# A change to a kernel

A Trainium2 kernel in raw Bass. Each change is traced through the code before it is run; then its result is given, and at the end why.

## The inputs

From the reference program:

~~~python
D_MODEL = 2048
BATCH = 1
SEQ = 256
DEPTH = 2
HEAD_DIM = 128
N_HEADS = D_MODEL // HEAD_DIM
D_MIX = N_HEADS * HEAD_DIM
FOX_HEADS = N_HEADS // 2
NSA_HEADS = N_HEADS - FOX_HEADS
NSA_KV_HEADS = 2
NSA_GROUP = NSA_HEADS // NSA_KV_HEADS
CMP_BLOCK = 32
CMP_STRIDE = 16
SEL_BLOCK = 64
SEL_TOPK = 16
WINDOW = 512
Q_BLOCK = 128
SEL_Q_CHUNK = 16
D_FF = 5632
CONV_WIDTH = 3
ROPE_THETA = 10000.0
FORGET_BIAS_INIT = 3.0
FORCE_BONUS = 1000.0
NEG_INF = -1e30
TINY = 1e-30
EPS = 1e-6
D_IN = 3 * FOX_HEADS * HEAD_DIM + FOX_HEADS + NSA_HEADS * HEAD_DIM + 6 * NSA_KV_HEADS * HEAD_DIM + 3 * NSA_HEADS
kernel_name = "hymba_fox_nsa_convffn_adaln"
_drawn_inputs = setup_inputs
def setup_inputs(seed: int = 0) -> dict:
    key = jax.random.key(seed)
    ks = jax.random.split(key, 20)
    f32 = jnp.float32
    nrm = lambda k, shape, sc: jax.random.normal(k, shape, f32) * sc
    L, D, HD = DEPTH, D_MODEL, HEAD_DIM
    return {
        "x": nrm(ks[0], (BATCH, SEQ, D), 1.0),
        "c": nrm(ks[1], (BATCH, D), 1.0),
        "attn_norm_g": 1.0 + nrm(ks[2], (L, D), 0.01),
        "ffn_norm_g": 1.0 + nrm(ks[3], (L, D), 0.01),
        "w_ada": nrm(ks[4], (L, D, 6 * D), 0.5 * D ** -0.5),
        "b_ada": nrm(ks[5], (L, 6 * D), 0.01),
        "w_in": nrm(ks[6], (L, D, D_IN), D ** -0.5),
        "b_fgate": FORGET_BIAS_INIT + nrm(ks[7], (L, FOX_HEADS), 0.5),
        "cmp_pos_k": nrm(ks[8], (L, CMP_BLOCK, HD), 0.02),
        "cmp_pos_v": nrm(ks[9], (L, CMP_BLOCK, HD), 0.02),
        "w_cmp1_k": nrm(ks[10], (L, CMP_BLOCK * HD, HD), (CMP_BLOCK * HD) ** -0.5),
        "w_cmp2_k": nrm(ks[11], (L, HD, HD), HD ** -0.5),
        "w_cmp1_v": nrm(ks[12], (L, CMP_BLOCK * HD, HD), (CMP_BLOCK * HD) ** -0.5),
        "w_cmp2_v": nrm(ks[13], (L, HD, HD), HD ** -0.5),
        "w_out": nrm(ks[14], (L, D_MIX, D), D_MIX ** -0.5),
        "w_up": nrm(ks[15], (L, D, 2 * D_FF), D ** -0.5),
        "conv_w": nrm(ks[16], (L, CONV_WIDTH, 2 * D_FF), CONV_WIDTH ** -0.5),
        "conv_b": nrm(ks[17], (L, 2 * D_FF), 0.01),
        "w_down": nrm(ks[18], (L, D_FF, D), D_FF ** -0.5),
        "final_norm_g": 1.0 + nrm(ks[19], (D,), 0.01),
    }
def setup_inputs(seed=0):
    import zlib
    import numpy as np
    out = dict(_drawn_inputs(seed))
    spreads = {}
    factors = {'attn_norm_g': 8.0,
     'ffn_norm_g': 8.0,
     'b_ada': 3.967,
     'cmp_pos_k': 8.0,
     'cmp_pos_v': 30.48,
     'conv_b': 8.0,
     'final_norm_g': 34.213}
    for name, (base, spread) in spreads.items():
        noise = np.random.default_rng([zlib.crc32(name.encode()), seed]).standard_normal(out[name].shape)
        drawn = base * np.exp(spread * noise) if base else spread * noise
        out[name] = __import__('jax').numpy.asarray(drawn.astype(out[name].dtype))
    for name, factor in factors.items():
        out[name] = (out[name] * factor).astype(out[name].dtype)
    return out
~~~

## The kernel

This version passes the check below. Parts that the changes do not touch are left out, as marked.

~~~python
from contextlib import ExitStack
import numpy as np
import concourse.bass as bass
from concourse import mybir
ALU = mybir.AluOpType
ACT = mybir.ActivationFunctionType
AX = mybir.AxisListType
F32 = mybir.dt.float32
F32R = mybir.dt.float32r
P = 128
D = 2048
T = 256
TB = T // P
KT = D // P
DEPTH = 2
HD = 128
FOX = 8
NSA = 8
KV = 2
GROUP = NSA // KV
FF = 5632
FT = FF // P
# ... lines 23 to 26 left out
NC = (T - CB) // CS + 1
SCALE = 1.0 / float(np.sqrt(HD))
ROOT = float(np.sqrt(HD))
EPS = 1e-6
NEG = -1e30
TINY = 1e-30
ZQ, ZK, ZV = 0, FOX, 2 * FOX
ZNQ = 3 * FOX
# ... lines 35 to 40 stand in the diff
V_GA, V_GF, V_BA = 0, KT, 2 * KT
V_CW = V_BA + 6 * KT
V_CB = V_CW + 2 * FT * 3
V_BF = V_CB + 2 * FT
V_L = V_BF + FOX
V_FIN = DEPTH * V_L
V_C = V_FIN + KT
V_N = V_C + KT
M_SHA, M_SCA, M_GA, M_SHF, M_SCF, M_GF = (KT * n for n in range(6))
C_ID = 0
C_NEG = C_ID + P
C_TRI = C_NEG + P
# ... lines 53 to 56 left out
C_SEL = C_C01 + TB * 16
C_N = C_SEL + FOX
# ... lines 59 to 79 left out
class Phase:
    def __init__(self, name, layer, iters, items, groups=0, ktiles=(), src=None, first_chunk=0):
        self.name, self.layer, self.iters, self.items = name, layer, iters, items
# ... lines 83 to 102 stand in the diff
        nonlocal chunk
        x = Phase(name, layer, iters, items, first_chunk=chunk, **k)
        chunk += x.chunks * iters
        ph.append(x)
    for l in range(DEPTH):
# ... lines 108 to 132 stand in the diff
        body(start)
    elif end > start:
        with eng.Fori(start, end) as i:
            body(i)
class Chain:
    def __init__(self, eng, sem):
        self.eng, self.sem, self.base, self.k, self.i, self.per = eng, sem, 0, 0, None, 0
    def __call__(self, ins):
        ins.then_inc(self.sem, 1)
        self.k += 1
        at = self.base + self.k if self.i is None else self.i * self.per + (self.base + self.k)
        self.eng.wait_ge(self.sem, at)
    def loop(self, start, end, per, body):
        self.base, self.k = self.base + self.k, 0
        def one(i):
            self.i, self.per, self.k = i, per, 0
            self.base -= start * per
            body(i)
            self.base += start * per
            assert self.k == per, (self.k, per)
        repeat(self.eng, start, end, one)
        self.i, self.k = None, 0
        self.base += per * (end - start)
def trunk(nc, xT, par, pos, consts, w_ada, w_in, w_cmp1_k, w_cmp1_v, w_cmp2_k, w_cmp2_v,
# ... lines 157 to 167 stand in the diff
    with ExitStack() as ctx:
        at = [(nc.sbuf_base + 31) // 32 * 32]
        def place(name, shape, dt=F32, offset=None):
            size = int(np.prod(shape[1:])) * 4
            if offset is None:
                offset = at[0]
                at[0] += (size + 31) // 32 * 32
            return nc.alloc_sbuf_tensor_at(name, shape, dt, offset=offset)
        def end_of(offset, shape):
            return offset + (int(np.prod(shape[1:])) * 4 + 31) // 32 * 32
        x_sb = place("x_sb", [P, KT, T])
        hb = place("hb", [P, KT, 2 * T], F32R)
        whi = place("whi", [P, HSLOTS, 4, 512], F32R)
        ring = at[0]
        raw = place("raw", [P, SLOTS, 4, 512])
        wlo = place("wlo", [P, SLOTS, 4, 512], F32R, offset=ring)
        par_sb = place("par_sb", [P, V_N])
        mod = place("mod", [P, DEPTH, 6 * KT])
        ones = place("ones", [P, P])
# ... lines 187 to 205 stand in the diff
        assert arena_end <= nc.sbuf_usable_end, (arena_end, nc.sbuf_usable_end)
        cur = [arena]
        def inside(name, shape, dt=F32):
            t = place(name, shape, dt, offset=cur[0])
            cur[0] = end_of(cur[0], shape)
            assert cur[0] <= arena_end, name
# ... lines 212 to 221 stand in the diff
        lf = inside("lf", [P, TB, FOX])
        ln1 = inside("ln1", [P, TB, FOX])
        gel = inside("gel", [P, KV * NC])
# ... lines 225 to 230 left out
        before = cur[0]
        xb = inside("xb", [P, 2, CB, KV * NC])
        rtmp = inside("rtmp", [P, NSA, T])
        cur[0] = before
# ... lines 235 to 247 left out
        ps = ctx.enter_context(nc.psum_tensor("ps", [P, 8, 512], F32))
        sem = {}
        def S(name):
            if name not in sem:
# ... lines 252 to 257 stand in the diff
        hi_ready, lo_ready = S("hi_ready"), S("lo_ready")
        ada_sum, mod_ready = S("ada_sum"), S("mod_ready")
        bank_full, half_out, bank_free = S("bank_full"), S("half_out"), S("bank_free")
        conv_y, conv_done, silu_done, prod_done, acthi, act_ready = (
            S(n) for n in ("conv_y", "conv_done", "silu_done", "prod_done", "acthi", "act_ready"))
        sq_ready, ss_ready, ssb_ready, var_ready, root_ready, t_ready, hh_ready, h_ready = (
            S(n) for n in ("sq_ready", "ss_ready", "ssb_ready", "var_ready", "root_ready", "t_ready",
                           "hh_ready", "h_ready"))
# ... lines 266 to 273 stand in the diff
                           "vsw_t", "vsw_ready"))
        zero_ready, stage_ready, r_ready, s_ready, vt_ready, vf_ready, nb_ready, p_ready, pn_ready = (
            S(n) for n in ("zero_ready", "stage_ready", "r_ready", "s_ready", "vt_ready", "vf_ready",
# ... lines 277 to 281 left out
        def flat(tile):
            return tile.rearrange("p o t -> p (o t)")
        def rows(w, k0, kn):
            return w[k0 * P:(k0 + kn) * P, :].rearrange("(k p) n -> p k n", p=P)
# ... lines 286 to 290 left out
        def _(sp):
            def slot_wait(s, i, x):
                if s < SLOTS:
# ... lines 294 to 317 stand in the diff
                k0, kn = sum(x.ktiles[:q]), x.ktiles[q]
                if x.name == "fox":
                    return rows(w_in[l], k0, kn)[:, :, bass.ds(i * 512, 512)]
                if x.name == "nsa":
                    return rows(w_in[l], k0, kn)[:, :, bass.ds(i * 512 + (FF0 + FOX), 512)]
                if x.name == "out":
                    return rows(w_out[l], k0, kn)[:, :, bass.ds(i * 512, 512)]
                if x.name == "down":
# ... lines 326 to 334 stand in the diff
                    if isinstance(src, list):
                        parts = [(raw[:, slot, :, v * 256:(v + 1) * 256], src[v]) for v in range(2)]
                    else:
                        n_rows = src.shape[1]
                        dst = raw[:, slot].rearrange("p k (j n) -> p (k j) n", n=P) if item[0] == "W" else raw[:, slot]
                        cut = (n_rows + 1) // 2
                        parts = [(dst[:, 0:cut], src[:, 0:cut]), (dst[:, cut:n_rows], src[:, cut:n_rows])]
# ... lines 342 to 351 stand in the diff
                        sp.wait_ge(x_done, 2 * l)
                    sp.dma_start(c_sb[:], consts).then_inc(ext_loaded, 16)
                    sp.dma_start(w2[:, 0, :], w_cmp2_k[l]).then_inc(ext_loaded, 16)
                    sp.dma_start(w2[:, 1, :], w_cmp2_v[l]).then_inc(ext_loaded, 16)
                    sp.dma_start(pos_sb[:], pos[l]).then_inc(ext_loaded, 16)
                    sp.dma_start(wx[:, :, 0:FOX], rows(w_in[l], 0, KT)[:, :, FF0:FF0 + FOX]).then_inc(ext_loaded, 16)
                    sp.dma_start(wx[:, :, FOX:32], rows(w_in[l], 0, KT)[:, :, NG0:D_IN]).then_inc(ext_loaded, 16)
                repeat(sp, 1, x.iters, lambda i, x=x: stream(x, i))
            for q in range(4):
                sp.wait_ge(hh_ready, 4 * (2 * DEPTH) + q + 1)
# ... lines 362 to 370 stand in the diff
            return i * x.a_per + (x.a0 + sum(y[0] == "A" for y in x.items[:posn]))
        @block.tensor
        def _(pe):
            pe.wait_ge(ones_ready, 1)
# ... lines 375 to 382 stand in the diff
                for b in range(BANKS):
                    if first:
                        pe.wait_ge(bank_free, i * (4 * x.groups) + (4 * (x.g0 + g) + b + 1))
                    for k in range(kn):
# ... lines 387 to 393 stand in the diff
                mm.then_inc(w_used, 1)
            def ada_total(x, i, posn):
                pe.wait_ge(ada_used, a_index(x, i, posn) + 1)
                for b in range(4):
                    mm = pe.matmul(ps[:, 4, b:b + 1], acc[:, b * P:(b + 1) * P], ones[:, 0:1], start=True, stop=True)
                mm.then_inc(ada_sum, 1)
            def run(x):
                def body(i):
# ... lines 402 to 412 stand in the diff
            def attention(l):
                pe.wait_ge(xlo_ready, l + 1)
                for tb in range(TB):
                    for k in range(KT):
                        hi = hb[:, k, tb * P:(tb + 1) * P]
# ... lines 418 to 421 left out
                        mm = pe.matmul(dst, lo, wxhi[:, k, :], start=False, stop=k == KT - 1)
                mm.then_inc(ext_sum, 1)
                pe.wait_ge(bank_free, tiles_out(phase("nsa", l)))
                for n, tile in enumerate((ZVS, ZVW)):
                    for g in range(KV):
                        for tb in range(TB):
                            dst = ps[:, 6 + n, (g * TB + tb) * P:(g * TB + tb + 1) * P]
                            mm = pe.transpose(dst, z[:, tile + g, tb * P:(tb + 1) * P], ident)
                mm.then_inc(vsw_t, 1)
                pe.wait_ge(lf_ready, l + 1)
                for tb in range(TB):
                    mm = pe.matmul(ps[0:FOX, 5, P:P + T], lf[:, tb, :], c_sb[:, C_TRI + tb * T:C_TRI + (tb + 1) * T],
                                   start=tb == 0, stop=tb == TB - 1)
                mm.then_inc(cum_ready, 1)
                x = phase("cmp", l)
                for kind in range(2):
                    pe.wait_ge(xb_ready, 2 * l + kind + 1)
                    for half in range(2):
                        arrived(pe, x, 0, 2 * kind + half)
                        for j in range(16):
                            w = raw[:, 2 * kind + half].rearrange("p k (j n) -> p (k j) n", n=P)[:, j, :]
                            mm = pe.matmul(ps[:, kind, 0:KV * NC], w, xb[:, kind, half * 16 + j, :],
# ... lines 444 to 457 left out
                def head(h, kv):
# ... lines 459 to 482 left out
                    def turn(u):
# ... lines 484 to 488 left out
                        for n, s in enumerate(src):
                            mm = pe.transpose(ps[:, 4 + u % 2, n * P:(n + 1) * P], s, ident)
                        mm.then_inc(pt_ready, 1)
                    def values(u):
# ... lines 493 to 497 left out
                        if u == 1:
                            mm = pe.matmul(ps[:, 7, 0:T], vc[0:NC, kv, :], ptc[0:NC, :], start=True, stop=False)
                        else:
                            v = vf if u == 0 else vsw[:, u - 2, kv]
                            t = pt[:, u - (u > 0)]
                            if u == 0:
                                pe.matmul(ps[:, 6, 0:P], v[:, 0, :], t[:, 0:P], start=True, stop=True)
                                pe.matmul(ps[:, 6, P:T], v[:, 0, :], t[:, P:T], start=True, stop=False)
                                mm = pe.matmul(ps[:, 6, P:T], v[:, 1, :], t[:, T:3 * P], start=False, stop=True)
                            else:
                                pe.matmul(ps[:, 7, P:T], v[:, 1, :], t[:, T:3 * P], start=False, stop=False)
                                mm = pe.matmul(ps[:, 7, 0:T], v[:, 0, :], t[:, 0:T], start=False, stop=u == 3)
                        mm.then_inc(pv_ready, 1)
# ... lines 511 to 514 left out
                    values(1)
                    turn(3)
                    values(2)
# ... lines 518 to 527 stand in the diff
                attention(l)
# ... lines 529 to 537 stand in the diff
        def _(act):
            own = Chain(act, act_own)
# ... lines 540 to 551 stand in the diff
                    act.wait_ge(bank_full, i * (3 * x.groups) + (3 * (x.g0 + g) + b + 1))
                else:
                    act.wait_ge(w_used, i * x.m_per + (x.m0 + (g + 1) * (x.m_per // x.groups)))
            def out_plain(x, i, g, stage):
                if stage:
                    return
# ... lines 558 to 564 stand in the diff
                l = x.layer
                G = i * x.groups + g
                n0 = (x.layer) * (FT // 2)
                if stage == 0:
                    for b in range(BANKS):
                        full_bank(x, i, g, b)
                        act.wait_ge(conv_done, G * 1 + (n0 + 1))
                        act.activation(ub[:, b, 2:T + 2], ps[:, b, T:2 * T], ACT.Copy).then_inc(half_out, 1)
# ... lines 573 to 578 stand in the diff
                                       scale=conv_col(l, tile, 2)).then_inc(conv_y, 1)
                elif stage == 2:
                    act.wait_ge(conv_done, G * 1 + (n0 + 2))
# ... lines 582 to 588 stand in the diff
                    for posn, item in enumerate(x.items):
                        if item[0] == "M":
                            split_hi(x, i, posn)
                            _, g, q = item
                            if q < 4 and not (first and g == 0):
                                if g == 0:
                                    evac(x, i - 1, x.groups - 1, q)
                                else:
                                    evac(x, i, g - 1, q)
                if x.m_per:
                    body(0, True)
                    repeat(act, 1, x.iters, lambda i: body(i, False))
                    for stage in range(4):
                        evac(x, x.iters - 1, x.groups - 1, stage)
# ... lines 603 to 617 stand in the diff
                        if final:
                            a = act.activation(nrm[:, k, :], nrm[:, k, :], ACT.Copy, scale=par_sb[:, V_FIN + k:V_FIN + k + 1])
# ... lines 620 to 627 left out
            def attention(l):
                act.wait_ge(ext_loaded, EXT * (l + 1))
                act.activation(wxhi[:], wx[:], ACT.Copy).then_inc(xhi_ready, 1)
# ... lines 631 to 634 left out
                act.wait_ge(lg_ready, l + 1)
# ... lines 636 to 638 left out
                act.activation(ln1[:], ln1[:], ACT.Ln, bias=1.0).then_inc(eg_ready, 1)
                for kind in range(2):
                    act.wait_ge(w1_used, 4 * l + 2 * kind + 2)
                    act.activation(gel[:], ps[:, kind, 0:KV * NC], ACT.Gelu_apprx_tanh).then_inc(gel_ready, 1)
                def head(h):
# ... lines 644 to 667 left out
                    act.activation(vf[:].rearrange("p t d -> p (t d)"), ps[:, 6, T:2 * T], ACT.Copy).then_inc(vf_ready, 1)
# ... lines 669 to 690 left out
        def _(dve):
            own = Chain(dve, dve_own)
            dve.sem_inc(bank_free, BANKS)
            dve.sem_inc(conv_done, 1)
            dve.sem_inc(o_done, 2)
            dve.memset(ones[:], 1.0).then_inc(ones_ready, 1)
# ... lines 697 to 723 stand in the diff
                dve.wait_ge(ada_sum, i * x.chunks + (first + 1))
                col = i * (4 * x.chunks) + (first % CHUNKS) * 4
                own(dve.tensor_tensor(mod[:, l, bass.ds(col, 4)], ps[:, 4, 0:4],
                                      par_sb[:, bass.ds(col + (l * V_L + V_BA), 4)], ALU.add))
            def out_plain(x, i, g, stage):
# ... lines 729 to 731 left out
                for b in range(BANKS):
# ... lines 733 to 735 left out
                    if x.name in ("fox", "nsa"):
                        at_ = tile + (ZNQ if x.name == "nsa" else 0)
                        dve.tensor_tensor(flat(z[:, bass.ds(at_, 1), :]), ps[:, b, 0:T], evb[:, b, :], ALU.add)\
                           .then_inc(bank_free, 1)
                    else:
                        own(dve.tensor_tensor(evb[:, b, :], ps[:, b, 0:T], evb[:, b, :], ALU.add))
                        gate_ = mod[:, l, bass.ds(tile + (M_GA if x.name == "out" else M_GF), 1)]
# ... lines 743 to 748 stand in the diff
                l = x.layer
                G = i * x.groups + g
                n0 = l * (FT // 2)
                if stage == 0:
                    for b in range(BANKS):
# ... lines 754 to 756 left out
                        dve.tensor_tensor(u, ps[:, b, 0:T], u, ALU.add).then_inc(bank_free, 1)
                elif stage == 1:
                    for tap in (1, 0):
                        for b in range(BANKS):
                            tile = G * 2 + (b % 2 + (b // 2) * FT)
                            if tap == 1:
                                dve.wait_ge(conv_y, G * 4 + (4 * n0 + b + 1))
# ... lines 764 to 766 left out
                            if tap == 1:
                                if b == BANKS - 1:
                                    own(a)
                            elif b == BANKS - 1:
# ... lines 771 to 783 stand in the diff
                    def only(i):
# ... lines 785 to 798 stand in the diff
                    pending = None if first or not x.chunks else (i - 1, x.chunks - 1)
                    for posn, item in enumerate(x.items):
                        if item[0] == "M":
                            split_lo(x, i, posn)
                            _, g, q = item
                            if q < 4 and not (first and g == 0):
                                if g == 0:
                                    evac(x, i - 1, x.groups - 1, q)
                                else:
                                    evac(x, i, g - 1, q)
                            if pending:
                                ada_out(x, *pending)
# ... lines 811 to 817 stand in the diff
                own.loop(1, x.iters, per, lambda i: body(i, False))
                for stage in range(4):
                    evac(x, x.iters - 1, x.groups - 1, stage)
                if x.chunks:
# ... lines 822 to 847 stand in the diff
                dve.tensor_tensor(hb[:, 4 * q:4 * q + 4, T:2 * T], nrm[:, 4 * q:4 * q + 4, :], hi, ALU.subtract)\
                   .then_inc(h_ready, 1)
# ... lines 850 to 867 left out
            def attention(l):
                dve.wait_ge(xhi_ready, l + 1)
                dve.tensor_tensor(wxlo[:], wx[:], wxhi[:].bitcast(F32), ALU.subtract).then_inc(xlo_ready, 1)
                dve.wait_ge(bank_free, tiles_out(phase("nsa", l)))
                blocks(1, l)
                dve.wait_ge(ext_sum, l + 1)
# ... lines 874 to 899 left out
                def head(h):
# ... lines 901 to 934 left out
                    def low_(n):
                        dve.wait_ge(ohi_ready, h * 2 + (l * 2 * FOX + n + 1))
                        tile = bass.ds(h + n * FOX, 1)
                        dve.tensor_tensor(flat(hb[:, tile, T:2 * T]), ps[:, 6 + n, 0:T], flat(hb[:, tile, 0:T]).bitcast(F32),
                                          ALU.subtract).then_inc(o_done, 1)
# ... lines 940 to 945 left out
                    scale(2)
                    scale(3)
# ... lines 948 to 954 stand in the diff
                run(phase("nsa", l))
                run(phase("ext", l))
                attention(l)
                run(phase("out", l))
                dve.wait_ge(bank_free, tiles_out(phase("out", l)))
                dve.sem_inc(x_done, 1)
# ... lines 961 to 964 left out
                dve.wait_ge(bank_free, tiles_out(phase("down", l)))
                dve.sem_inc(x_done, 1)
            norm(2 * DEPTH)
# ... lines 968 to 974 stand in the diff
                pool.memset(Lb[0:FOX, :], 1.0)
                pool.memset(Rall[32:32 + FOX, :], 1.0).then_inc(zero_ready, 1)
                def stage(h):
                    pool.tensor_copy(qf[:], flat(z[:, bass.ds(h + ZQ, 1), :]))
                    pool.tensor_copy(vfT[:], flat(z[:, bass.ds(h + ZV, 1), :]))
                    pool.tensor_copy(qn[:], flat(z[:, bass.ds(h + ZNQ, 1), :])).then_inc(stage_ready, 1)
                pool.wait_ge(bias_ready, l + 1)
                pool.wait_ge(cmp_ready, 2 * l + 2)
                own(pool.memset(prc[:], 0.0))
                stage(0)
                def following(h):
# ... lines 986 to 991 stand in the diff
    import concourse.bacc as _bacc
    from concourse import mybir as _mybir
# ... lines 994 to 1020 left out
    args = [nc.dram_tensor(k, v.shape, _mybir.dt.from_np(v.dtype), kind="ExternalInput").ap()
            for k, v in arrays.items()]
    args.append(nc.dram_tensor("out_T", _OUT, _mybir.dt.float32, kind="ExternalOutput").ap())
# ... lines 1024 to 1027 left out
~~~

## The check

Each version is built for the chip and then run in the instruction-level simulator with its race detector on. The run must end, and the outputs must be finite and agree with the reference within bounds. A version can fail by a data race, a semaphore race, a deadlock, NaN or inf, wrong values, a read of memory that it has not written, or a refusal by the build. The simulator fills memory that was never written with NaN and refuses most reads of bytes that still belong to an earlier tile. The race detector takes semaphore waits and drains, with what follows from them, as order. Queue order serves between TensorE's matmuls and transposes, except in the row-tile case below; on another engine it does not order a compute instruction's write after an earlier compute instruction's read, whatever the distance. It also counts as data races, when nothing orders them, two engines on one PSUM bank and 32-partition quadrant, reads included; two matmuls from different row tiles of one tiling mode into one bank and quadrant; and two Pool instructions in which different Q7 cores both read or both write the same 16 partitions, the cores being counted from each operand's start partition. A wait on an engine's compute instruction covers its earlier compute instructions. Most reads of SBUF or PSUM bytes last written under another tensor's name are refused, padding included.

## Change 1, to the kernel above

~~~diff
--- before.py
+++ after.py
@@ -35,6 +35,7 @@
 ZKC, ZVC, ZKS, ZVS, ZKW, ZVW = (ZNQ + NSA + KV * n for n in range(6))
 ZT = ZNQ + NSA + 6 * KV
 SLOTS = 4
+ASLOTS = 4
 HSLOTS = 2
 BANKS = 4
 CHUNKS = 6 * D // 512
@@ -83,20 +84,21 @@
         self.groups, self.ktiles, self.src, self.first_chunk = groups, ktiles, src, first_chunk
         self.m_per = sum(x[0] == "M" for x in items)
         self.a_per = sum(x[0] == "A" for x in items)
-        self.chunks = self.a_per // 4
-def weave(groups, steps, adas, every):
+        self.r_per = len(items) - self.a_per
+        self.chunks = self.a_per // KT
+def weave(groups, steps, adas):
     out, a = [], 0
     for g in range(groups):
         for q in range(steps):
             out.append(("M", g, q))
-            if (g * steps + q + 1) % every == 0 and a < adas:
-                out.append(("A", a // 4, a % 4))
+            for _ in range(adas):
+                out.append(("A", a // KT, a % KT))
                 a += 1
     return out
 def plan():
     four = (4, 4, 4, 4)
     down = (4,) * 8 + (3,) * 4
-    only = [("A", 0, r) for r in range(4)]
+    only = [("A", 0, r) for r in range(KT)]
     w1 = [("W", 0, r) for r in range(4)]
     ph, chunk = [], 0
     def add(name, layer, iters, items, **k):
@@ -108,25 +110,25 @@
         a = 4 if l == 0 else 0
         if l == 0:
             add("pre", l, 8, only)
-        add("fox", l, 6, weave(1, 4, a, 1), groups=1, ktiles=four)
-        add("nsa", l, 5, weave(1, 4, a, 1), groups=1, ktiles=four)
+        add("fox", l, 6, weave(1, 4, a), groups=1, ktiles=four)
+        add("nsa", l, 5, weave(1, 4, a), groups=1, ktiles=four)
         add("ext", l, 1, only)
         add("cmp", l, 1, w1)
-        add("out", l, 4, weave(1, 4, a, 1), groups=1, ktiles=four)
-        add("up", l, 11, weave(2, 4, a, 2), groups=2, ktiles=four)
-        add("down", l, 4, weave(1, 12, 3 * a, 1), groups=1, ktiles=down)
+        add("out", l, 4, weave(1, 4, a), groups=1, ktiles=four)
+        add("up", l, 11, weave(2, 4, a // 2), groups=2, ktiles=four)
+        add("down", l, 4, weave(1, 12, a), groups=1, ktiles=down)
     assert chunk == DEPTH * CHUNKS
-    s = m = a = g = w = 0
+    s = m = a = g = w = r = 0
     kinds = []
     for x in ph:
-        x.s0, x.m0, x.a0, x.g0, x.w0 = s, m, a, g, w
-        assert s % SLOTS == 0 and len(x.items) % SLOTS == 0 and m % HSLOTS == 0 and x.m_per % HSLOTS == 0
-        kinds += [y[0] for y in x.items] * x.iters
-        s += len(x.items) * x.iters
+        x.s0, x.m0, x.a0, x.g0, x.r0 = s, m, a, g, r
+        assert s % SLOTS == 0 and x.r_per % SLOTS == 0 and x.a_per % ASLOTS == 0
+        kinds += [y[0] for y in x.items if y[0] != "A"] * x.iters
+        s += x.r_per * x.iters
+        r += BANKS * x.iters * (x.name in ("out", "down"))
         m += x.m_per * x.iters
         a += x.a_per * x.iters
         g += x.groups * x.iters
-        w += sum(y[0] == "W" for y in x.items) * x.iters
     return ph, kinds
 def repeat(eng, start, end, body):
     if end - start == 1:
@@ -157,11 +159,9 @@
           w_out, w_up, w_down, out):
     phases, kinds = plan()
     nm = [0]
-    na = [0]
     nw = [0]
     for k in kinds:
         nm.append(nm[-1] + (k == "M"))
-        na.append(na[-1] + (k == "A"))
         nw.append(nw[-1] + (k == "W"))
     def phase(name, l):
         return next(x for x in phases if x.name == name and x.layer == l)
@@ -187,19 +187,13 @@
         acc = place("acc", [P, 512])
         cact = place("cact", [P, KT])
         acol = place("acol", [P, KT])
-        evb = place("evb", [P, BANKS, T])
+        ada_raw = place("ada_raw", [P, ASLOTS, 512])
         scratch = at[0]
         ub = place("ub", [P, 4, T + 2])
+        ssum = place("ssum", [P, T], offset=scratch)
+        scratch = at[0]
         yb = place("yb", [P, 4, T])
-        sb_ = place("sb_", [P, 2, T])
-        scratch_end = at[0]
-        c_sb = place("c_sb", [P, C_N], offset=scratch)
-        o = end_of(scratch, [P, C_N])
-        wx = place("wx", [P, KT, 32], offset=o)
-        wxlo = place("wxlo", [P, KT, 32], F32R, offset=o)
-        o = end_of(o, [P, KT, 32])
-        wxhi = place("wxhi", [P, KT, 32], F32R, offset=o)
-        assert end_of(o, [P, KT, 32]) <= scratch_end
+        evb = place("evb", [P, BANKS, T], offset=scratch)
         arena = at[0]
         actb = place("actb", [P, FT, 2 * T], F32R)
         arena_end = at[0]
@@ -212,10 +206,15 @@
             return t
         z = inside("z", [P, ZT, T])
         nrm = place("nrm", [P, KT, T], offset=arena)
-        ssum = inside("ssum", [P, T])
-        rstd = inside("rstd", [P, T])
+        c_sb = inside("c_sb", [P, C_N])
+        wx_at = cur[0]
+        wx = inside("wx", [P, KT, 32])
+        wxlo = place("wxlo", [P, KT, 32], F32R, offset=wx_at)
+        wxhi = inside("wxhi", [P, KT, 32], F32R)
         w2 = inside("w2", [P, 2, P])
         pos_sb = inside("pos_sb", [P, 2, CB])
+        var = inside("var", [P, T])
+        rstd = inside("rstd", [P, T])
         lg = inside("lg", [P, TB, 32])
         eg = inside("eg", [P, TB, 32])
         gate = inside("gate", [P, TB, 3 * NSA])
@@ -252,6 +251,8 @@
                 sem[name] = ctx.enter_context(nc.semaphore(name))
             return sem[name]
         full = [S(f"slot_full{n}") for n in range(SLOTS)]
+        ada_full = [S(f"ada_full{n}") for n in range(ASLOTS)]
+        acol_ready, sq_added = S("acol_ready"), S("sq_added")
         x_loaded, par_loaded, ext_loaded = S("x_loaded"), S("par_loaded"), S("ext_loaded")
         stored = S("stored")
         w_used, w1_used, ada_used = S("w_used"), S("w1_used"), S("ada_used")
@@ -266,8 +267,8 @@
         hhi_ready = S("hhi_ready")
         x_done, cact_ready, ones_ready = S("x_done"), S("cact_ready"), S("ones_ready")
         dve_own, act_own, pool_own = S("dve_own"), S("act_own"), S("pool_own")
-        xhi_ready, xlo_ready, ext_sum, lg_ready, eg_ready, lf_ready, cum_ready, bias_ready = (
-            S(n) for n in ("xhi_ready", "xlo_ready", "ext_sum", "lg_ready", "eg_ready", "lf_ready",
+        xsq_ready, xhi_ready, xlo_ready, ext_sum, lg_ready, eg_ready, lf_ready, cum_ready, bias_ready = (
+            S(n) for n in ("xsq_ready", "xhi_ready", "xlo_ready", "ext_sum", "lg_ready", "eg_ready", "lf_ready",
                            "cum_ready", "bias_ready"))
         xb_ready, gel_ready, cmp_ready, cmpc_ready, vsw_t, vsw_ready = (
             S(n) for n in ("xb_ready", "gel_ready", "cmp_ready", "cmpc_ready",
@@ -294,24 +295,16 @@
                     return
                 def need(s):
                     old = s - SLOTS
-                    return {"M": (w_used, nm), "A": (ada_used, na), "W": (w1_used, nw)}[kinds[old]][0], \
-                        {"M": nm, "A": na, "W": nw}[kinds[old]][old + 1]
+                    who, counts = {"M": (w_used, nm), "W": (w1_used, nw)}[kinds[old]]
+                    return who, counts[old + 1]
                 if isinstance(i, int):
-                    who, count = need(s)
-                    sp.wait_ge(who, count)
+                    sp.wait_ge(*need(s))
                 else:
-                    n = len(x.items)
-                    (who, c1), (_, c2) = need(s), need(s + n) if x.iters > 2 else need(s)
+                    (who, c1), (_, c2) = need(s), need(s + x.r_per)
                     sp.wait_ge(who, (i - 1) * (c2 - c1) + c1)
             def source(x, i, item):
                 kind, g, q = item
                 l = x.layer
-                if kind == "A":
-                    c = x.first_chunk + g
-                    lc = c // CHUNKS
-                    if x.iters > 1:
-                        assert (c + (x.iters - 1) * x.chunks) // CHUNKS == lc
-                    return rows(w_ada[lc], 4 * q, 4)[:, :, bass.ds(i * (512 * x.chunks) + (c % CHUNKS) * 512, 512)]
                 if kind == "W":
                     w = (w_cmp1_k, w_cmp1_v)[q // 2][l]
                     return w[(q % 2) * 16 * P:(q % 2 + 1) * 16 * P, :].rearrange("(j p) n -> p j n", p=P)
@@ -326,9 +319,8 @@
                     return rows(w_down[l], k0, kn)[:, :, bass.ds(i * 512, 512)]
                 return [rows(w_up[l], k0, kn)[:, :, bass.ds(i * 512 + (g * 256 + v * FF), 256)] for v in range(2)]
             def stream(x, i):
-                n = len(x.items)
-                for posn, item in enumerate(x.items):
-                    s = x.s0 + (i if isinstance(i, int) else 1) * n + posn
+                for posn, item in enumerate(y for y in x.items if y[0] != "A"):
+                    s = x.s0 + (i if isinstance(i, int) else 1) * x.r_per + posn
                     slot_wait(s, i, x)
                     slot = s % SLOTS
                     src = source(x, i, item)
@@ -342,10 +334,11 @@
                     for d_, s_ in parts:
                         sp.dma_start(d_, s_).then_inc(full[slot], 16)
             sp.dma_start(par_sb[:], par).then_inc(par_loaded, 16)
+            sp.dma_start(x_sb[:], xT).then_inc(x_loaded, 16)
             for x in phases:
+                if not x.r_per:
+                    continue
                 stream(x, 0)
-                if x.name == "pre":
-                    sp.dma_start(x_sb[:], xT).then_inc(x_loaded, 16)
                 if x.name == "fox":
                     l = x.layer
                     if l:
@@ -362,9 +355,11 @@
                 sp.dma_start(out[:, 4 * q:4 * q + 4, :], nrm[:, 4 * q:4 * q + 4, :]).then_inc(stored, 16)
             sp.wait_ge(stored, 64)
         EXT = 6 * 16
+        def ring_pos(x, posn):
+            return sum(y[0] != "A" for y in x.items[:posn])
         def arrived(eng, x, i, posn):
-            per = len(x.items) // SLOTS
-            eng.wait_ge(full[posn % SLOTS], i * (32 * per) + 32 * (x.s0 // SLOTS + posn // SLOTS + 1))
+            per, n = x.r_per // SLOTS, ring_pos(x, posn)
+            eng.wait_ge(full[n % SLOTS], i * (32 * per) + 32 * (x.s0 // SLOTS + n // SLOTS + 1))
         def m_index(x, i, posn):
             return i * x.m_per + (x.m0 + sum(y[0] == "M" for y in x.items[:posn]))
         def a_index(x, i, posn):
@@ -375,8 +370,12 @@
             def main_step(x, i, posn):
                 _, g, q = x.items[posn]
                 m = m_index(x, i, posn)
-                mi = sum(y[0] == "M" for y in x.items[:posn])
+                mi = ring_pos(x, posn)
                 pe.wait_ge(lo_ready, m + 1)
+                if x.name in ("fox", "up"):
+                    pe.wait_ge(h_ready, 4 * (2 * x.layer + (x.name == "up")) + q + 1)
+                if x.name == "down":
+                    pe.wait_ge(act_ready, FT // 2 * x.layer + (sum(x.ktiles[:q + 1]) + 1) // 2)
                 first, last = q == 0, q == len(x.ktiles) - 1
                 k0, kn = sum(x.ktiles[:q]), x.ktiles[q]
                 rhs = actb if x.name == "down" else hb
@@ -387,7 +386,7 @@
                         w = slice(b * P, (b + 1) * P)
                         pe.matmul(ps[:, b, :], whi[:, mi % HSLOTS, k, w], rhs[:, k0 + k, :],
                                   start=first and k == 0, stop=False)
-                        mm = pe.matmul(ps[:, b, T:2 * T], wlo[:, posn % SLOTS, k, w], rhs[:, k0 + k, 0:T],
+                        mm = pe.matmul(ps[:, b, T:2 * T], wlo[:, mi % SLOTS, k, w], rhs[:, k0 + k, 0:T],
                                        start=False, stop=last and k == kn - 1)
                     if last and b < BANKS - 1:
                         mm.then_inc(bank_full, 1)
@@ -402,11 +401,14 @@
                     for posn, item in enumerate(x.items):
                         if item[0] == "M":
                             main_step(x, i, posn)
-                        elif item[0] == "A" and item[2] == 3:
+                        elif item[0] == "A" and item[2] == KT - 1:
                             ada_total(x, i, posn)
                 repeat(pe, 0, x.iters, body)
             def norm(n):
-                pe.wait_ge(ss_ready, n + 1)
+                if n:
+                    pe.wait_ge(sq_added, BANKS + KT * n)
+                else:
+                    pe.wait_ge(ss_ready, 1)
                 pe.matmul(ps[:, 5, 0:T], ones[:], ssum[:], start=True, stop=True).then_inc(ssb_ready, 1)
             ident = c_sb[:, C_ID:C_ID + P]
             neg = c_sb[:, C_NEG:C_NEG + P]
@@ -518,10 +520,10 @@
                     values(3)
                 for kv in range(KV):
                     repeat(pe, kv * GROUP, (kv + 1) * GROUP, lambda h, kv=kv: head(h, kv))
-            run(phase("pre", 0))
             for l in range(DEPTH):
                 norm(2 * l)
-                pe.wait_ge(h_ready, 4 * (2 * l + 1))
+                if l == 0:
+                    run(phase("pre", 0))
                 run(phase("fox", l))
                 run(phase("nsa", l))
                 run(phase("ext", l))
@@ -529,9 +531,7 @@
                 pe.wait_ge(o_done, 2 + 2 * FOX * (l + 1))
                 run(phase("out", l))
                 norm(2 * l + 1)
-                pe.wait_ge(h_ready, 4 * (2 * l + 2))
                 run(phase("up", l))
-                pe.wait_ge(act_ready, FT // 2 * (l + 1))
                 run(phase("down", l))
             norm(2 * DEPTH)
         @block.scalar
@@ -540,12 +540,12 @@
             act.wait_ge(par_loaded, 16)
             act.activation(cact[:], par_sb[:, V_C:V_C + KT], ACT.Silu).then_inc(cact_ready, 1)
             def split_hi(x, i, posn):
-                mi = sum(y[0] == "M" for y in x.items[:posn])
+                mi = ring_pos(x, posn)
                 kn = x.ktiles[x.items[posn][2]]
                 arrived(act, x, i, posn)
                 if not (isinstance(i, int) and i == 0 and x.m0 + mi < HSLOTS):
                     act.wait_ge(w_used, i * x.m_per + (x.m0 + mi - HSLOTS + 1))
-                act.activation(whi[:, mi % HSLOTS, 0:kn, :], raw[:, posn % SLOTS, 0:kn, :], ACT.Copy)\
+                act.activation(whi[:, mi % HSLOTS, 0:kn, :], raw[:, mi % SLOTS, 0:kn, :], ACT.Copy)\
                    .then_inc(hi_ready, 1)
             def full_bank(x, i, g, b):
                 if b < BANKS - 1:
@@ -558,7 +558,14 @@
                 for b in range(BANKS):
                     full_bank(x, i, g, b)
                     act.wait_ge(bank_free, i * (4 * x.groups) + (4 * (x.g0 + g) + b + 1))
+                    if x.name in ("out", "down"):
+                        act.wait_ge(sq_added, i * BANKS + (x.r0 + b + 1))
                     act.activation(evb[:, b, :], ps[:, b, T:2 * T], ACT.Copy).then_inc(half_out, 1)
+                if x.name in ("out", "down"):
+                    for b in range(BANKS):
+                        act.wait_ge(bank_free, i * (4 * x.groups) + (4 * (x.g0 + g) + b + 1 + BANKS))
+                        act.activation(evb[:, b, :], flat(x_sb[:, bass.ds(i * BANKS + b, 1), :]), ACT.Square)\
+                           .then_inc(sq_ready, 1)
             def conv_col(l, tile, n):
                 return par_sb[:, bass.ds(tile * 3 + (l * V_L + V_CW + n), 1)]
             def out_conv(x, i, g, stage):
@@ -573,6 +580,8 @@
                 elif stage == 1:
                     for b in range(BANKS):
                         tile = G * 2 + (b % 2 + (b // 2) * FT)
+                        if b == 0:
+                            act.wait_ge(act_ready, G + n0)
                         act.wait_ge(bank_free, i * (4 * x.groups) + (BANKS + 4 * (x.g0 + g) + b + 1))
                         act.activation(yb[:, b, :], ub[:, b, 2:T + 2], ACT.Identity,
                                        bias=par_sb[:, bass.ds(tile + (l * V_L + V_CB), 1)],
@@ -582,7 +591,7 @@
                     act.activation(yb[:, 0:2, :], yb[:, 0:2, :], ACT.Silu).then_inc(silu_done, 1)
                 else:
                     act.wait_ge(prod_done, G * 1 + (n0 + 1))
-                    act.activation(actb[:, bass.ds(G * 2, 2), 0:T], sb_[:], ACT.Copy).then_inc(acthi, 1)
+                    act.activation(actb[:, bass.ds(G * 2, 2), 0:T], yb[:, 0:2, :], ACT.Copy).then_inc(acthi, 1)
             def run(x):
                 evac = out_conv if x.name == "up" else out_plain
                 def body(i, first):
@@ -603,15 +612,14 @@
             def norm(n):
                 final = n == 2 * DEPTH
                 l = n // 2
-                if n:
-                    act.wait_ge(x_done, n)
-                else:
+                if n == 0:
                     act.wait_ge(x_loaded, 16)
-                for q in range(4):
-                    act.activation(nrm[:, 4 * q:4 * q + 4, :], x_sb[:, 4 * q:4 * q + 4, :], ACT.Square).then_inc(sq_ready, 1)
+                    act.activation(nrm[:], x_sb[:], ACT.Square).then_inc(xsq_ready, 1)
                 act.wait_ge(var_ready, n + 1)
-                act.activation(rstd[:], ssum[:], ACT.Sqrt).then_inc(root_ready, 1)
+                act.activation(rstd[:], var[:], ACT.Sqrt).then_inc(root_ready, 1)
                 shift = M_SHF if n % 2 else M_SHA
+                if not final:
+                    act.wait_ge(acol_ready, n + 1)
                 for q in range(4):
                     act.wait_ge(t_ready, 4 * n + q + 1)
                     for k in range(4 * q, 4 * q + 4):
@@ -697,27 +705,25 @@
             dve.wait_ge(cact_ready, 1)
             def split_lo(x, i, posn):
                 kn = x.ktiles[x.items[posn][2]]
-                mi = sum(y[0] == "M" for y in x.items[:posn])
-                slot = posn % SLOTS
+                mi = ring_pos(x, posn)
+                slot = mi % SLOTS
                 dve.wait_ge(hi_ready, m_index(x, i, posn) + 1)
                 dve.tensor_tensor(wlo[:, slot, 0:kn, :], raw[:, slot, 0:kn, :],
                                   whi[:, mi % HSLOTS, 0:kn, :].bitcast(F32), ALU.subtract).then_inc(lo_ready, 1)
             def ada_step(x, i, posn):
-                r = x.items[posn][2]
-                slot = posn % SLOTS
-                arrived(dve, x, i, posn)
-                for k in range(4):
-                    kt = 4 * r + k
-                    c = cact[:, kt:kt + 1]
-                    if kt == 0:
-                        a = dve.tensor_scalar(acc[:], raw[:, slot, k, :], c, None, ALU.mult)
-                    else:
-                        a = dve.scalar_tensor_tensor(out=acc[:], in0=raw[:, slot, k, :], scalar=c, in1=acc[:],
-                                                     op0=ALU.mult, op1=ALU.add)
-                    if k < 3:
-                        own(a)
+                kt = x.items[posn][2]
+                n = sum(y[0] == "A" for y in x.items[:posn])
+                slot = n % ASLOTS
+                per = x.a_per // ASLOTS
+                dve.wait_ge(ada_full[slot], i * (16 * per) + 16 * (x.a0 // ASLOTS + n // ASLOTS + 1))
+                c = cact[:, kt:kt + 1]
+                if kt == 0:
+                    a = dve.tensor_scalar(acc[:], ada_raw[:, slot, :], c, None, ALU.mult)
+                else:
+                    dve.wait_ge(ada_used, a_index(x, i, posn))
+                    a = dve.scalar_tensor_tensor(out=acc[:], in0=ada_raw[:, slot, :], scalar=c, in1=acc[:],
+                                                 op0=ALU.mult, op1=ALU.add)
                 a.then_inc(ada_used, 1)
-                dve.wait_ge(ada_used, a_index(x, i, posn) + 1)
             def ada_out(x, i, c):
                 first = x.first_chunk + c
                 l = first // CHUNKS
@@ -743,6 +749,12 @@
                         xt = flat(x_sb[:, bass.ds(tile, 1), :])
                         dve.scalar_tensor_tensor(out=xt, in0=evb[:, b, :], scalar=gate_, in1=xt,
                                                  op0=ALU.mult, op1=ALU.add).then_inc(bank_free, 1)
+                if x.name in ("out", "down"):
+                    for b in range(BANKS):
+                        n = i * BANKS + (x.r0 + b + 1)
+                        dve.wait_ge(sq_ready, n)
+                        dve.wait_ge(sq_added, n + (BANKS - 1))
+                        dve.tensor_tensor(ssum[:], ssum[:], evb[:, b, :], ALU.add).then_inc(sq_added, 1)
             def conv_col(l, tile, n):
                 return par_sb[:, bass.ds(tile * 3 + (l * V_L + V_CW + n), 1)]
             def out_conv(x, i, g, stage):
@@ -771,13 +783,12 @@
                                 a.then_inc(conv_done, 1)
                 elif stage == 2:
                     dve.wait_ge(silu_done, G * 1 + (n0 + 1))
-                    dve.tensor_tensor(sb_[:], yb[:, 0:2, :], yb[:, 2:4, :], ALU.mult).then_inc(prod_done, 1)
+                    dve.tensor_tensor(yb[:, 0:2, :], yb[:, 0:2, :], yb[:, 2:4, :], ALU.mult).then_inc(prod_done, 1)
                 else:
                     dve.wait_ge(acthi, G * 1 + (n0 + 1))
                     hi = actb[:, bass.ds(G * 2, 2), 0:T]
-                    dve.tensor_tensor(actb[:, bass.ds(G * 2, 2), T:2 * T], sb_[:], hi.bitcast(F32), ALU.subtract)\
+                    dve.tensor_tensor(actb[:, bass.ds(G * 2, 2), T:2 * T], yb[:, 0:2, :], hi.bitcast(F32), ALU.subtract)\
                        .then_inc(act_ready, 1)
-                    dve.wait_ge(act_ready, G * 1 + (n0 + 1))
             def run(x):
                 evac = out_conv if x.name == "up" else out_plain
                 if not x.m_per:
@@ -785,14 +796,15 @@
                         for posn, item in enumerate(x.items):
                             if item[0] == "A":
                                 ada_step(x, i, posn)
-                                if item[2] == 3:
+                                if item[2] == KT - 1:
                                     ada_out(x, i, item[1])
                     if x.a_per:
-                        own.loop(0, x.iters, 13 * x.chunks, only)
+                        own.loop(0, x.iters, x.chunks, only)
                     return
-                per = 13 * x.chunks
+                per = x.chunks
                 if x.name in ("out", "down"):
                     per += 4
+                    own(dve.memset(ssum[:], 0.0))
                 if x.name == "up":
                     per += x.groups
                 def body(i, first):
@@ -811,7 +823,7 @@
                                 pending = None
                         else:
                             ada_step(x, i, posn)
-                            if item[2] == 3:
+                            if item[2] == KT - 1:
                                 pending = (i, item[1])
                     assert pending is None or pending[1] == x.chunks - 1
                 body(0, True)
@@ -822,26 +834,36 @@
                     ada_out(x, x.iters - 1, x.chunks - 1)
             def norm(n):
                 final = n == 2 * DEPTH
-                l = n // 2
-                dve.wait_ge(sq_ready, 4 * n + 4)
-                dve.tensor_reduce(ssum[:], nrm[:].rearrange("p k t -> p t k"), AX.X, ALU.add).then_inc(ss_ready, 1)
-                if not final:
-                    gain = V_GF if n % 2 else V_GA
-                    scl = M_SCF if n % 2 else M_SCA
-                    own(dve.scalar_tensor_tensor(out=acol[:], in0=mod[:, l, scl:scl + KT], scalar=1.0,
-                                                 in1=par_sb[:, l * V_L + gain:l * V_L + gain + KT],
-                                                 op0=ALU.add, op1=ALU.mult))
+                if n == 0:
+                    dve.wait_ge(xsq_ready, 1)
+                    dve.tensor_reduce(ssum[:], nrm[:].rearrange("p k t -> p t k"), AX.X, ALU.add).then_inc(ss_ready, 1)
+                else:
+                    column_scale(n)
                 dve.wait_ge(ssb_ready, n + 1)
-                dve.tensor_scalar(ssum[:], ps[:, 5, 0:T], 1.0 / D, EPS, ALU.mult, ALU.add).then_inc(var_ready, 1)
+                dve.tensor_scalar(var[:], ps[:, 5, 0:T], 1.0 / D, EPS, ALU.mult, ALU.add).then_inc(var_ready, 1)
                 dve.wait_ge(root_ready, n + 1)
                 own(dve.reciprocal(rstd[:], rstd[:]))
                 for q in range(4):
                     dve.tensor_tensor(nrm[:, 4 * q:4 * q + 4, :], x_sb[:, 4 * q:4 * q + 4, :],
                                       rstd[:].unsqueeze(1).broadcast_to([P, 4, T]), ALU.mult).then_inc(t_ready, 1)
-                    if not final and q:
+                    if n and not final and q:
                         low(n, q - 1)
+                if n == 0:
+                    run(phase("pre", 0))
+                    column_scale(0)
+                    for q in range(3):
+                        low(n, q)
                 if not final:
                     low(n, 3)
+            def column_scale(n):
+                if n == 2 * DEPTH:
+                    return
+                l = n // 2
+                gain = V_GF if n % 2 else V_GA
+                scl = M_SCF if n % 2 else M_SCA
+                dve.scalar_tensor_tensor(out=acol[:], in0=mod[:, l, scl:scl + KT], scalar=1.0,
+                                         in1=par_sb[:, l * V_L + gain:l * V_L + gain + KT],
+                                         op0=ALU.add, op1=ALU.mult).then_inc(acol_ready, 1)
             def low(n, q):
                 dve.wait_ge(hhi_ready, 4 * n + q + 1)
                 hi = hb[:, 4 * q:4 * q + 4, 0:T].bitcast(F32)
@@ -948,7 +970,6 @@
                     low_(0)
                     low_(1)
                 own.loop(0, FOX, 18, head)
-            run(phase("pre", 0))
             for l in range(DEPTH):
                 norm(2 * l)
                 run(phase("fox", l))
@@ -968,7 +989,29 @@
         @block.gpsimd
         def _(pool):
             own = Chain(pool, pool_own)
+            def load_ada(x):
+                def one(i, n):
+                    c = x.first_chunk + n // KT
+                    lc = c // CHUNKS
+                    assert (c + (x.iters - 1) * x.chunks) // CHUNKS == lc
+                    if not (isinstance(i, int) and x.a0 + i * x.a_per + n < ASLOTS):
+                        pool.wait_ge(ada_used, i * x.a_per + (x.a0 + n - ASLOTS + 1))
+                    k = n % KT
+                    pool.dma_start(ada_raw[:, n % ASLOTS, :],
+                                   w_ada[lc, k * P:(k + 1) * P, bass.ds(i * (512 * x.chunks) + (c % CHUNKS) * 512, 512)])\
+                        .then_inc(ada_full[n % ASLOTS], 16)
+                def body(i):
+                    for n in range(x.a_per):
+                        one(i, n)
+                if x.a_per:
+                    body(0)
+                    repeat(pool, 1, x.iters, body)
+            def loads(l, *names):
+                for name in names:
+                    load_ada(phase(name, l))
+            loads(0, "pre")
             for l in range(DEPTH):
+                loads(l, "fox", "nsa", "ext")
                 pool.wait_ge(bank_free, tiles_out(phase("nsa", l)))
                 own(pool.memset(Lb[:], 0.0))
                 own(pool.memset(Rall[:], 0.0))
@@ -986,6 +1029,7 @@
                     pool.wait_ge(vt_ready, h + (l * FOX + 1))
                     stage(h + 1)
                 repeat(pool, 0, FOX - 1, following)
+                loads(l, "out", "up", "down")
 _OUT = (P, KT, T)
 def kernel(**inputs):
     import numpy as _np
~~~

### Trace

1. Hunks in order.
- Constants: `ASLOTS = 4`.
- Phase and weave: `r_per` counts non-A items, `chunks = a_per // KT`, and A items become one k-tile each.
- plan: new ada counts, new `r0`, and `kinds` without A.
- trunk: `na` is dropped.
- Space: `ada_raw` is added, `ssum` is laid on `ub`, `evb` on `yb`, and `sb_` goes. `c_sb`, `wx`, `wxlo`, `wxhi` and the new `var` move into the arena.
- Semaphores: `ada_full0..3`, `acol_ready`, `sq_added`, `xsq_ready`.
- SP: the ring carries M and W only, and x is loaded early.
- PE: slots come from `ring_pos`, h and act waits move into each step, and norm waits on `sq_added`.
- ACT: out_plain waits on `sq_added`, then writes squares into `evb`. out_conv waits on `act_ready`, and norm squares only for n = 0.
- DVE: ada_step per k-tile, adds into `ssum`, product into `yb`, norm reshaped, `column_scale` added.
- Pool: issues the `w_ada` loads.

2. Do the ada chunks still total 48? Layer 0 gives pre 8, fox 6, nsa 5, ext 1, out 4, up 11 (8 steps of 2 = 16 = one chunk) and down 4*3 = 12 (12 steps of 4 = 48 = three chunks). That sums to 47, and ext of layer 1 adds one. `assert chunk == DEPTH * CHUNKS` holds at 48. Pre covers chunks 0 to 7, which are mod columns 0 to 31, the shift and scale that norm 0 needs. Chunk 24, the first of layer 1, falls at the start of up, so the layer assert in `load_ada` holds.

3. Ring slots. Only `r_per` items advance s: fox 4, nsa 4, cmp 4, out 4, up 8, down 12, all multiples of 4. For fox i = 0 the items sit at positions 0, 5, 10, 15, and `ring_pos` gives 0, 1, 2, 3. SP enumerates the filtered list and gives the same slots. `arrived` waits for 32, 64, ... per slot, which matches two DMAs of 16 each. The phases with no ring items are skipped by `if not x.r_per`. The indices agree.

4. ada slots. Pool's element n of pre at i = 0 goes to slot n % 4 and adds 16 to `ada_full`. DVE waits for 16 * (n // 4 + 1). Element 4 waits `ada_used >= 1`, meaning element 0 has been consumed. At i = 3, n = 0 the wait is 48 + 0 - 4 + 1 = 45, so element 44, slot 0, has been used. Is `acc` overwritten at kt 0 while PE reads it? `ada_out` waits `ada_sum` before the next chunk: in pre immediately, in fox after the next M and before the next A. Each kt > 0 step waits `ada_used` up to its predecessor. This pipeline is ordered, and one semaphore per slot carries only one DMA in flight.

5. Space. x_sb 16384, hb 32768, whi 16384, raw 32768, par 4032, mod 768, ones 512, acc 2048, cact and acol 128, ada_raw 8192, ub 4128, yb 4096 and actb 90112 sum to 212320 bytes. The Trainium skill's SBUF page puts the usable part at about 208 KiB, 212992 bytes. That leaves 672 bytes before `nc.sbuf_base`, whose value is not printed. The sum is tight, but it shows no excess. The arena contents depend on omitted lines, so that inner total cannot be formed.

6. norm 0. SP loads x, ACT squares into `nrm` and raises `xsq_ready`, DVE reduces into `ssum` and raises `ss_ready`, and PE multiplies and raises `ssb_ready`. DVE writes `var`, and ACT takes the root into `rstd`. DVE writes `nrm` and then runs pre. ACT waits `acol_ready >= 1`, which `column_scale(0)` raises after pre. PE runs pre after its norm matmul, so `ada_sum` progresses. Pool issues pre's loads first. There is no cycle here.

7. Shared bytes. May `memset(ssum)` at down overwrite `ub` bytes still being read? The last tap raises `conv_done`, ACT waits for it before silu, and DVE waits `silu_done`. The tap reads are therefore complete. ACT's first yb write in up follows DVE's `evb` reads through `var_ready`. Where the padding of `ub` is zeroed lies in omitted lines. `ub[:, 0, 0:2]` overlaps `ssum`, so its place relative to norm cannot be judged.

8. Now `sq_added`. Which lines raise it? Only `dve.tensor_tensor(ssum[:], ssum[:], evb[:, b, :], ALU.add).then_inc(sq_added, 1)`. Which lines wait on it?
- ACT, out_plain: `act.wait_ge(sq_added, i * BANKS + (x.r0 + b + 1))`.
- DVE: `dve.wait_ge(sq_added, n + (BANKS - 1))`.
- PE: `sq_added, BANKS + KT * n`.

For out of layer 0, r0 = 0, i = 0, b = 0: ACT waits for 1, DVE with n = 1 waits for 4, and PE at norm 1 waits for 4 + 16 = 20. All three presume a starting value of BANKS = 4.

9. Is that starting value given? The DVE prologue reads `dve.sem_inc(bank_free, BANKS)`, `dve.sem_inc(conv_done, 1)`, `dve.sem_inc(o_done, 2)`, then the memset of `ones`, which leads straight to the hunk at old line 697. The line offset is +8 both after the ACT norm hunk and at that hunk, so nothing was inserted between them. The name `sq_added` did not exist before, so no omitted line can raise it. Every other hunk lacks such a line. The semaphore starts at 0.

10. Following it through: fox, nsa, ext and attention do not touch `sq_added`. In out, i = 0, PE fills banks 0 to 3 and raises `bank_full` and `w_used`. ACT's `evac(x, 0, 0, 0)`, met in the second trip's first M item, passes `full_bank` and `bank_free` and then stops at `sq_added >= 1`. `half_out` is not raised for bank 0, so DVE gets no low half to add and raises neither `bank_free` nor `sq_added`. Even if it reached the adds, it would wait for 4 with nothing raising it. PE then stops at `bank_free` or `lo_ready`, and SP on `w_used`. All engines are stuck, on every schedule.

11. Remaining places. `acol` is rewritten in norm 1, after ACT's earlier reads are covered by the hh waits. `yb[:, 0:2]` as an in-place product is elementwise, and ACT's next write waits `act_ready`. The w_ada DMAs from Pool are plain fp32 copies and legal there. Moving `c_sb` over `actb` bytes is guarded in layer 1 by `x_done >= 2`.

12. Weighing: the missing initial increment of `sq_added` is certain and is met in the first output projection of layer 0. The unseen zeroing of `ub` would matter only later, and the build total shows no overflow. The forecast is that the run stops with ACT waiting for `sq_added >= 1`: a deadlock.

Verdict before the run: it deadlocks (chance of passing: 3 in 100).

### Result

The version deadlocked.

~~~text
DeadlockException: Deadlock detected!
simulate(): machine quiescent with 23 timeline(s) still parked — deadlock:
  core 0 I-12068: parked on SemWait { wait: SyncWait { sync_type: semaphore, id: 114, ant_name: Some("w_used"), wait_mode: sem_ge_reg, wait_value: None, wait_reg: Some("SP_tmp_295") }, receive_overhead_ns: 0 }
  core 0 I-12530: parked on SemWait { wait: SyncWait { sync_type: semaphore, id: 116, ant_name: Some("ada_used"), wait_mode: sem_ge_reg, wait_value: None, wait_reg: Some("Pool_tmp_11190") }, receive_overhead_ns: 8 }
  core 0 I-2036: parked on SemWait { wait: SyncWait { sync_type: semaphore, id: 123, ant_name: Some("bank_free"), wait_mode: sem_ge_reg, wait_value: None, wait_reg: Some("PE_tmp_2032") }, receive_overhead_ns: 29 }
[cut]
~~~

## Trying a fix

Steps 8 to 10 found it: SP parked on `w_used`, Pool on `ada_used` and PE on `bank_free` fit ACT stuck at `sq_added >= 1`; the message is cut before showing ACT. The repair must supply the missing `BANKS` credits, once, beside the prologue's other credits.

~~~diff
--- before.py
+++ after.py
@@ -702,4 +702,5 @@
             dve.sem_inc(conv_done, 1)
             dve.sem_inc(o_done, 2)
+            dve.sem_inc(sq_added, BANKS)
             dve.memset(ones[:], 1.0).then_inc(ones_ready, 1)
             dve.wait_ge(cact_ready, 1)
~~~

With 4 credits ACT's first four waits pass, the first add meets its wait for 4, and 16 adds bring norm 1 to 20; each later phase adds 16 against `r0` stepping by 16. No space changes. The main risk is one the deadlock hid: `ssum` shares bytes with `ub`, whose padding is likely zeroed in left-out lines; a zeroing before norm 1 would spoil the sum. A pass is more likely than not. Chance of passing: 85 in 100.

The patched version passed the check.

The run confirms the cause: with the four credits the version ends with right values. It was not run on a chip. The patch cures the fault, adds no order beyond what the waits were written for, and gives up no overlap or part of the change. The forecast's likely zeroing of `ub` padding was a guess at left-out lines; the pass rules out harm there in the simulator. No printed line shows another missing credit.

## Why change 1 failed

The rule comes from the code: a wait that guards a buffer free at the start must be met for the first uses by a credit that does not depend on that wait, or ask for 0 at the first use, as `act.wait_ge(act_ready, G + n0)` does, or be skipped for them, as `split_hi` and `load_ada` skip theirs. Before the change no running sum read `evb`; besides the wait for the full bank, the copies into it waited only on `bank_free`, which has its credit from `dve.sem_inc(bank_free, BANKS)`. A chip would hang too, by the same arithmetic (not run).

The trace in hindsight. The forecast was right, by the true cause. Step 8 decided it by listing the only increment and the three waits, which ask for 1, 4 and 4 + 16 = 20. Step 9 closed it: the hunk headers give an offset of +8 on both sides, so no hidden line adds an increment. Step 10 allowed PE to stop at `bank_free` or `lo_ready`, and the message shows the first. Recounted and holding: 47 + 1 chunks, 45 for `ada_used`, 212320 bytes with 672 left. Steps 5 and 7 left `nc.sbuf_base`, the arena total and the zeroing of `ub` to unprinted lines; the patched version passes with them unchanged, which settles them for the simulator.

To carry over. When a change adds a semaphore whose waits are offset by a credit, as with a buffer free at the start, work out the first wait by hand and find the line that gives the credit before the first increment that depends on it.
